# A change to a kernel

A Trainium2 kernel in raw Bass. Each change is traced through the code before it is run; then its result is given, and at the end why.

## The inputs

From the reference program:

~~~python
D_MODEL = 2048
BATCH = 1
SEQ = 256
DEPTH = 1
CHUNK = 64
D_MIX = D_MODEL
HEAD_DIM = 128
D_A = D_MIX // 2
D_B = D_MIX - D_A
H_A = D_A // HEAD_DIM
H_B = D_B // HEAD_DIM
LEFT_CHUNKS = 8
BAND = (LEFT_CHUNKS + 1) * CHUNK
MAX_REL = 128
IDX_H = 16
IDX_D = 64
TOPK_MAX = 256
Q_BLOCK = 128
EPS = 1e-6
SPLIT_SIZES = [D_A, D_A, D_A, D_A, D_B, D_B, D_B, D_B, IDX_H * IDX_D, IDX_D, IDX_H]
D_IN = sum(SPLIT_SIZES)
kernel_name = "hybrid_chunked_relpos_dsa_block"
_drawn_inputs = setup_inputs
def setup_inputs(seed: int = 0) -> dict:
    key = jax.random.key(seed)
    kx, kg, kin, krb, kout, kf = jax.random.split(key, 6)
    x = jax.random.normal(kx, (BATCH, SEQ, D_MODEL), jnp.float32)
    norm_gain = 1.0 + 0.01 * jax.random.normal(kg, (DEPTH, D_MODEL), jnp.float32)
    w_in = jax.random.normal(kin, (DEPTH, D_MODEL, D_IN), jnp.float32) * (D_MODEL ** -0.5)
    rel_bias = 0.5 * jax.random.normal(krb, (DEPTH, H_A, 2 * MAX_REL + 1), jnp.float32)
    w_out = jax.random.normal(kout, (DEPTH, D_MIX, D_MODEL), jnp.float32) * (D_MIX ** -0.5)
    final_gain = 1.0 + 0.01 * jax.random.normal(kf, (D_MODEL,), jnp.float32)
    return {"x": x, "norm_gain": norm_gain, "w_in": w_in, "rel_bias": rel_bias,
            "w_out": w_out, "final_gain": final_gain}
def setup_inputs(seed=0):
    import zlib
    import numpy as np
    out = dict(_drawn_inputs(seed))
    spreads = {}
    factors = {}
    for name, (base, spread) in spreads.items():
        noise = np.random.default_rng([zlib.crc32(name.encode()), seed]).standard_normal(out[name].shape)
        drawn = base * np.exp(spread * noise) if base else spread * noise
        out[name] = __import__('jax').numpy.asarray(drawn.astype(out[name].dtype))
    for name, factor in factors.items():
        out[name] = (out[name] * factor).astype(out[name].dtype)
    return out
~~~

## The kernel

This version passes the check below. Parts that the changes do not touch are left out, as marked.

~~~python
import concourse.bass as bass
from concourse import mybir
from contextlib import ExitStack
P = 128
D = 2048
T = 256
TM = T // P
KT = D // P
CB = 512
HD = 128
HEADS = 8
CHUNK = 64
MAX_REL = 128
IDX_H, IDX_D = 16, 64
TOP = 64
EPS = 1e-6
NARROW = IDX_D + IDX_H
WIDE = CB + NARROW
WIDE_STEP = 640
PART = 320
REST = WIDE - PART
V_REST = CB - PART
QT = T - CHUNK
assert TOP == CHUNK
QK_SCALE = HD ** -0.5
IDX_SCALE = IDX_H ** -0.5 * IDX_D ** -0.5
BIG = 1e30
MASKED = -1e30
NOT_ADMITTED = -1e38
TAKEN = -3e38
G_WIDE, G_QI, G_INDEX, G_VB, G_VA, G_QKA, G_GATE, G_OUT, G_END = 1, 2, 3, 8, 9, 10, 14, 18, 22
ROW_VB, VA_FIRST, ROW_VA = 6, 8, 9
# ... lines 33 to 39 stand in the diff
    ALU = mybir.AluOpType
    ACT = mybir.ActivationFunctionType
    AX = mybir.AxisListType
    ds = bass.ds
    with ExitStack() as ctx:
        def sb(name, shape, dt=f32):
            return ctx.enter_context(nc.sbuf_tensor(name, shape, dt))
        def pb(name, shape):
            return ctx.enter_context(nc.psum_tensor(name, shape, f32))
        def sem(name):
            return ctx.enter_context(nc.semaphore(name))
        raw_slots = sb("raw_slots", [P, RING, UK * WIDE])
        hi_slots = sb("hi_slots", [P, RING, UK * WIDE_STEP], f32r)
        lo_slots = sb("lo_slots", [P, RING, UK * WIDE_STEP], f32r)
        w_raw = raw_slots[:, :, 0:UK * CB]
        w_hi = hi_slots[:, :, 0:UK * CB].rearrange("p r (k c) -> p r k c", k=UK)
        w_lo = lo_slots[:, :, 0:UK * CB].rearrange("p r (k c) -> p r k c", k=UK)
# ... lines 57 to 59 left out
        a_hi, a_lo = acts[:, :, 0, :], acts[:, :, 1, :]
# ... lines 61 to 80 left out
        dist1 = sb("dist1", [P, T])
# ... lines 82 to 85 left out
        ones_mat = sb("ones_mat", [P, P])
        rk = sb("rk", [P, T])
# ... lines 88 to 92 left out
        ones = sb("ones", [P, 1])
# ... lines 94 to 103 left out
        z = sb("z", [P, TM, CB])
        gate = z[:, :, :].rearrange("p h (f t) -> p h f t", f=2)
        ident = sb("ident", [P, P])
        gain = sb("gain", [P, KT])
        fgain = sb("fgain", [P, D])
        ssq = sb("ssq", [P, TM])
        rstd = sb("rstd", [P, TM])
        zsq = sb("zsq", [P, TM, 4])
        zpart = sb("zpart", [P, TM])
        zrstd = sb("zrstd", [P, TM])
        xT_land = qk[:, :, :].rearrange("p c t -> p (c t)").rearrange("p (k t) -> p k t", k=KT)
        acc = pb("acc", [P, 4 * CB])
        aux = [pb(f"aux{i}", [P, CB]) for i in range(4)]
        w_landed = [sem(f"w_landed{s}") for s in range(RING)]
        hi_done = sem("hi_done")
# ... lines 119 to 125 stand in the diff
        row_landed = sem("row_landed")
        fgain_landed = sem("fgain_landed")
        ext_ready = sem("ext_ready")
        ext_stored = sem("ext_stored")
        bias_landed = sem("bias_landed")
        res_landed = sem("res_landed")
        out_landed = sem("out_landed")
        zeroed = sem("zeroed")
        cleared = sem("cleared")
        patterned = sem("patterned")
        a0_done = sem("a0_done")
        ahi_done = sem("ahi_done")
        alo_done = sem("alo_done")
        half_hi = sem("half_hi")
# ... lines 140 to 145 stand in the diff
        w_scaled = sem("w_scaled")
        kit_done = sem("kit_done")
        aux_read = [sem(f"aux{i}_read") for i in range(4)]
        v_hi_done = sem("v_hi_done")
        acc_out = [sem("acc0_out"), sem("acc1_out")]
        feat_out = sem("feat_out")
        low_out = sem("low_out")
# ... lines 153 to 207 left out
        v0_hi_flat, v0_lo_flat, v1_flat = (flat(t[:, :, :]) for t in (v0_hi, v0_lo, v1))
        o_flat = o[:, :, :, :].rearrange("p b m c -> p (b m c)")
        x_square = o_flat.rearrange("p (u c) -> p u c", u=UNITS)
        x_sum = x_square[:, 0, :]
        bias_back = o_flat[:, D:2 * D].rearrange("p (h k) -> p h k", h=HEADS)
        w_hi4 = hi_slots[:, :, 0:UK * CB].rearrange("p r (k c) -> p r k c", k=2 * UK)
        w_lo4 = lo_slots[:, :, 0:UK * CB].rearrange("p r (k c) -> p r k c", k=2 * UK)
        raw_wide = raw_slots[:, :, :].rearrange("p r (k c) -> p r k c", k=UK)
        hi_wide, lo_wide = (t[:, :, :].rearrange("p r (k c) -> p r k c", k=UK) for t in (hi_slots, lo_slots))
        nhi_flat, nlo_flat = parts_hi[:, :], parts_lo[:, :]
        ki_hi, ki_both = nhi_flat[:, 0:2 * T], nhi_flat[:, 4 * T:5 * T]
        qi_twice = (nhi_flat[:, 2 * T:2 * T + 2 * QT], nlo_flat[:, 0:2 * QT])
        qi_lo = nlo_flat[:, 2 * T:2 * T + 2 * QT]
        rows = (slice(0, IDX_D), slice(IDX_D, P))
        k_hi, k_lo = (t[:, 0:2 * T].rearrange("p (h t) -> p h t", h=2) for t in (nhi_flat, nlo_flat))
        q_hi, q_lo = (t[:, 2 * T:2 * T + 2 * P].rearrange("p (h t) -> p h t", h=2) for t in (nhi_flat, nlo_flat))
# ... lines 224 to 229 stand in the diff
                        (1, slice(2 * CB, 1408)))
        SCALAR_PART = slice(1408, D)
        V_COLUMNS = (slice(0, PART), slice(PART, CB))
        block = ctx.enter_context(nc.Block())
        @block.sync
        def _(sp):
            def load(u, src):
                sp.dma_start(w_raw[:, u % RING, :], src).then_inc(w_landed[u % RING], 16)
            def load_features(u, rows):
                half, j = u // 4, u % 4
# ... lines 240 to 266 stand in the diff
                    load_features(u, w_blocks[ds(row, 1), :, :, :].rearrange("o u p c -> p (o u) c"))
            def token_block(g, row):
                for u in range(UNITS):
                    sp.wait_ge(lo_done, g * UNITS + (u - RING + 1))
                    load(u, w_blocks[ds(row, 1), u, :, :].rearrange("o p c -> (o p) c"))
            with sp.Fori(G_QI, G_VB) as g:
                feature_block(g, g - G_QI)
            with sp.Fori(G_VB, G_VA) as g:
                token_block(g, g - (G_VB - ROW_VB - 1))
            token_block(G_VA, ROW_VA)
            with sp.Fori(G_QKA, G_OUT) as g:
                feature_block(g, g)
            with sp.Fori(G_OUT, G_END) as g:
                for u in range(UNITS):
                    sp.wait_ge(lo_done, g * UNITS + (u - RING + 1))
                    load(u, wo_blocks[ds(g - G_OUT, 1), u, :, :].rearrange("o p c -> (o p) c"))
            for n, (m, c) in enumerate(VECTOR_PARTS):
                sp.wait_ge(vector_scaled, n + 1)
                sp.dma_start(out[m * P:m * P + P, c], z_gain[:, m, c]).then_inc(out_landed, 16)
            sp.wait_ge(out_landed, 16 * (len(VECTOR_PARTS) + 1))
        @block.gpsimd
        def _(pool):
            pool.dma_start(gain[:, :], norm_gain).then_inc(gain_landed, 16)
            nc.gpsimd.memset(ident[:, :], 0.0).then_inc(cleared, 1)
            nc.gpsimd.memset(ones[:, :], 1.0).then_inc(cleared, 1)
            nc.gpsimd.memset(ones_mat[:, :], 1.0).then_inc(cleared, 1)
            for h in range(HEADS):
                nc.gpsimd.memset(neg_slope[:, h:h + 1], -(2.0 ** (-8.0 * (h + 1) / HEADS))).then_inc(cleared, 1)
            pool.wait_ge(cleared, 3 + HEADS)
# ... lines 296 to 299 left out
            pool.wait_ge(xT_landed[UNITS - 1], 16)
# ... lines 301 to 303 left out
            def split_q(i):
                pool.wait_ge(feat_out, i + 1)
                for h in range(2):
                    nc.gpsimd.tensor_tensor(qi_twice[h][rows[h], :], qiT[rows[h], i, :],
                                            ones[rows[h], :].broadcast_to((IDX_D, 2 * QT)),
                                            ALU.mult).then_inc(qhi_done, 1)
# ... lines 310 to 312 left out
                for h in range(2):
                    nc.gpsimd.tensor_tensor(qi_lo[rows[h], :], qiT[rows[h], i, :],
                                            qi_twice[h][rows[h], :].bitcast(f32), ALU.subtract).then_inc(qnow_ready, 1)
            split_q(0)
            pool.wait_ge(ext_stored, 16)
            pool.wait_ge(summed, UNITS)
# ... lines 319 to 325 left out
            pool.wait_ge(scored, HEADS)
            pool.dma_start(x_flat.rearrange("p (m d) -> p m d", m=TM), x).then_inc(res_landed, 16)
        @block.tensor
        def _(pe):
            def mm3(dst, k, m, hi, lo, start, stop):
                t = slice(m * P, m * P + P)
                nc.tensor.matmul(dst, a_hi[:, k, t], hi, start=start, stop=False)
                nc.tensor.matmul(dst, a_hi[:, k, t], lo, start=False, stop=False)
                return nc.tensor.matmul(dst, a_lo[:, k, t], hi, start=False, stop=stop)
            def unit(g, u):
                pe.wait_ge(lo_done, g * UNITS + (u + 1))
                for kk in range(UK):
                    k = u * UK + kk
                    for m in range(TM):
                        dst = acc[:, ds((g % 2) * (TM * CB) + m * CB, CB)]
                        last = mm3(dst, k, m, w_hi[:, u % RING, kk, :], w_lo[:, u % RING, kk, :],
                                   k == 0, k == KT - 1)
                last.then_inc(mm_done, 1)
# ... lines 344 to 346 left out
            def feature_unit(g, u, start_token=0):
# ... lines 348 to 351 left out
                pe.wait_ge(lo_done, g * UNITS + (u + 1))
                for q in range(2 * UK):
                    k = 2 * (4 * (j // 2) + q) + j % 2
                    for f in range(2):
                        bank = (2 * pair + f) * CB
                        whole = acc[:, bank:bank + 2 * n].rearrange("p (x t) -> p x t", x=2)
                        nc.tensor.matmul(whole, w_hi4[:, u % RING, q, f * HD:f * HD + HD], acts[:, k, :, tokens],
                                         start=(k == 0), stop=False)
                    for f in range(2):
                        bank = (2 * pair + f) * CB
                        last = nc.tensor.matmul(acc[:, bank:bank + n], w_lo4[:, u % RING, q, f * HD:f * HD + HD],
                                                a_hi[:, k, tokens], start=False, stop=(k == KT - 1))
                last.then_inc(mm_done, 1)
            zeros = flat(ki_bd[:, :, :])[:, 0:CB - HD // 2]
            pe.wait_ge(zeroed, 1)
            for m in range(TM):
                nc.tensor.matmul(acc[:, m * CB:m * CB + P], ki_bd[:, 0, 0:P], ki_bd[:, 0, 0:P], start=True, stop=True)
            pe.wait_ge(zeroed, 3)
# ... lines 370 to 436 stand in the diff
                    both_out(2)
                feature_unit(G_QI, u, CHUNK)
                if u == 5:
                    pe.wait_ge(patterned, 1)
                    pe.wait_ge(aux_read[1], 1)
                    for m in range(TM):
                        last = nc.tensor.transpose(aux[0][:, m * P:m * P + P], ki_nat[:, m, :], ident[:, :])
                    last.then_inc(kit_done, 1)
            def index_late(i, c):
# ... lines 446 to 449 left out
                pe.wait_ge(aux_read[0], 2 * i + (AUX0_INDEX + c))
                t1 = slice(P + c * P, P + c * P + P)
                nc.tensor.matmul(aux[0][:, :], qi_lo[:, t1], ki_hi, start=True, stop=False)
# ... lines 453 to 456 left out
            def index_early(i):
                pe.wait_ge(aux_read[1], i + AUX1_INDEX)
# ... lines 459 to 489 left out
            def score_pair(pair, k_chunk):
                pe.wait_ge(q_staged, pair + 1)
                pe.wait_ge(aux_read[0], pair + AUX0_PAIRS)
                pe.wait_ge(aux_read[1], pair + AUX1_PAIRS)
# ... lines 494 to 503 left out
            def transpose_pair(pair):
                pe.wait_ge(normed, pair + 1)
                pe.wait_ge(aux_read[2], pair + AUX23_PAIRS)
# ... lines 507 to 513 left out
            def value_pair(pair):
                pe.wait_ge(aux_read[1], pair + (AUX1_PAIRS + 1))
                pe.wait_ge(aux_read[2], pair + (AUX23_PAIRS + 1))
                pe.wait_ge(aux_read[3], pair + AUX23_PAIRS)
# ... lines 518 to 521 left out
                for h, c in enumerate(heads):
                    dst = aux[3][:, h * T:h * T + T]
# ... lines 524 to 562 left out
            for u in range(UNITS - RING):
                unit(g, u)
            for m in range(TM):
                for u in range(UNITS - RING, UNITS):
                    pe.wait_ge(lo_done, g * UNITS + (u + 1))
                    for kk in range(UK):
                        k = u * UK + kk
                        bank = ((g % 2) * TM + m) * CB
                        last = mm3(acc[:, bank:bank + CB], k, m, w_hi[:, u % RING, kk, :], w_lo[:, u % RING, kk, :],
                                   False, k == KT - 1)
                last.then_inc(tail_done, 1)
        @block.scalar
        def _(act):
            def split_hi(g, c):
                u = c % UNITS
                s = u % RING
                act.wait_ge(w_landed[s], g * (16 * UNITS // RING) + 16 * (c // RING + 1))
# ... lines 580 to 590 stand in the diff
                nc.scalar.activation(dst, acc[:, ds((g % 2) * (TM * CB), CB)], ACT.Copy,
                                     scale=rstd[:, 0:1]).then_inc(v_hi_done, 1)
            def features_low(g, half, early, n=T):
                pair = half
                act.wait_ge(mm_done, g * UNITS + (4 * half + 4))
                if not (isinstance(g, int) and g == G_QI):
                    act.wait_ge(feat_out, feature_use(g, half, early) - 1)
                parts = acc[:, 2 * pair * CB:2 * pair * CB + 2 * CB].rearrange("p (f c) -> p f c", f=2)
                nc.scalar.activation(low[:, half, :, 0:n], parts[:, :, n:2 * n], ACT.Copy).then_inc(low_out, 1)
            act.dma_start(xT_land[:, 0, :], xT[:, 0, :]).then_inc(xT0_landed, 16)
            nc.scalar.preload_act_table(ACT.Exp)
            def a_part(k):
                nc.scalar.activation(a_hi[:, k, :], xT_land[:, k, :], ACT.Copy,
                                     scale=gain[:, k:k + 1]).then_inc(ahi_done, 1)
# ... lines 605 to 650 stand in the diff
            for c, src in zip(V_COLUMNS, (acc[:, 2 * CB:2 * CB + PART], aux[0][:, 0:V_REST])):
                last = nc.scalar.activation(v0_hi_flat[:, c], src, ACT.Copy, scale=rstd[:, 0:1])
            last.then_inc(v_hi_done, 1)
            for c in range(4, 8):
                split_hi(G_QI, c)
                if c == 6:
                    features_low(G_QI, 0, 1, QT)
            split_hi(G_QI, 8)
            split_hi(G_QI, 9)
            act.wait_ge(aux_read[0], 1)
            nc.scalar.activation(ki_hi, flat(ki_bd[:, :, :]), ACT.Copy).then_inc(khi_done, 1)
            nc.scalar.activation(ki_both[rows[0], :], ki_bd[rows[0], 0, :], ACT.Copy).then_inc(kboth_done, 1)
# ... lines 663 to 667 left out
            def late_relu(i, c):
                act.wait_ge(iscored, 2 * i + (c + 1))
                act.wait_ge(isum_done, 2 * i + (c + 1))
                nc.scalar.activation(flat(relu1[:, :, :]), aux[0][:, :], ACT.Relu).then_inc(aux_read[0], 1)
            def early_relu(i):
                act.wait_ge(iscored0, i + 1)
                act.wait_ge(isum0_done, i + 1)
                nc.scalar.activation(flat(relu0[:, :, :]), aux[1][:, 0:2 * P], ACT.Relu).then_inc(aux_read[1], 1)
# ... lines 676 to 704 left out
            def stage_q(q_chunk, k_chunk, keys):
# ... lines 706 to 710 left out
                nc.scalar.activation(k_hi, k_tile, ACT.Copy).then_inc(q_staged, 1)
# ... lines 712 to 714 left out
            def exps(pair, rated):
                for t, p in enumerate((p1, p0)):
                    act.wait_ge(max_done, 2 * pair + (t + 1))
                    for h in range(2):
                        if rated:
                            last = nc.scalar.activation(p[:, h, :], p[:, h, :], ACT.Exp, bias=neg_top[:, t, h:h + 1],
                                                        scale=q_rate[:, 1 - t:2 - t], accum_out=p_sum[:, t, h:h + 1])
# ... lines 722 to 725 left out
            def pT_out(pair):
                act.wait_ge(pt_done, pair + 1)
                nc.scalar.activation(pT_hi, aux[2][:, :], ACT.Copy).then_inc(pt_hi_done, 1)
                nc.scalar.activation(flat(pT1[:, :, :]), aux[1][:, 0:2 * P], ACT.Copy).then_inc(aux_read[1], 1)
            def output(pair):
                act.wait_ge(pv_done, pair + 1)
                nc.scalar.activation(o_flat[:, ds(pair * 2 * T, 2 * T)], aux[3][:, :], ACT.Copy,
                                     scale=0.5).then_inc(aux_read[3], 1)
# ... lines 734 to 752 left out
            def tanh_gate(i, half):
                act.wait_ge(gate_rated, 2 * i + (half + 1))
                nc.scalar.activation(t_gate[:, half, :], z[:, half, :], ACT.Tanh, scale=0.5).then_inc(tanh_done, 1)
# ... lines 756 to 776 left out
            def y_hi(q):
                act.wait_ge(y_done, q + 1)
                act.wait_ge(mm_done, (G_OUT - 1) * UNITS + (6 if q < 4 else 8))
                nc.scalar.activation(a_hi[:, UK * q:UK * q + UK, :],
                                     o_flat[:, q * 2 * T:(q + 1) * 2 * T].rearrange("p (k t) -> p k t", k=UK),
                                     ACT.Copy).then_inc(yhi_done, 1)
# ... lines 783 to 816 left out
            for m in range(TM):
                square(3, m)
                act.wait_ge(zsq_done, 7 + m)
                nc.scalar.activation(zrstd[:, m:m + 1], zsq[:, m, 3:4], ACT.Sqrt, bias=zpart[:, m:m + 1],
                                     scale=1.0 / D).then_inc(fin_std, 1)
            act.wait_ge(fin_rstd, 2)
            act.wait_ge(zg_done, 8)
            nc.scalar.activation(z_gain[:, 1, SCALAR_PART], z_gain[:, 1, SCALAR_PART], ACT.Copy,
                                 scale=zrstd[:, 1:2]).then_inc(scalar_scaled, 1)
# ... lines 826 to 828 left out
        def _(dve):
            def split_lo(g, c):
                s = c % RING
                dve.wait_ge(hi_done, g * UNITS + (c + 1))
                nc.vector.tensor_tensor(lo_slots[:, s, 0:UK * CB], w_raw[:, s, :], hi_slots[:, s, 0:UK * CB].bitcast(f32),
                                        ALU.subtract).then_inc(lo_done, 1)
            def block_out(g, n, columns):
                dve.wait_ge(mm_done, g * UNITS + UNITS)
                nc.vector.tensor_scalar(v1_flat[:, columns], acc[:, ds((g % 2) * (TM * CB) + CB, CB)], rstd[:, 1:2],
                                        None, ALU.mult).then_inc(acc_out[1], 1)
                dve.wait_ge(v_hi_done, n)
                nc.vector.scalar_tensor_tensor(v0_lo_flat[:, columns], acc[:, ds((g % 2) * (TM * CB), CB)],
                                               rstd[:, 0:1], v0_hi_flat[:, columns].bitcast(f32), ALU.mult,
                                               ALU.subtract).then_inc(acc_out[0], 1)
            def queries_out(g, half, c):
# ... lines 844 to 849 left out
                nc.vector.tensor_tensor(late, parts[:, :, CHUNK:QT], low[:, half, :, CHUNK:QT],
                                        ALU.add).then_inc(feat_out, 1)
            def features_out(g, half, early, dst, count=None):
# ... lines 853 to 855 left out
                nc.vector.tensor_tensor(dst, parts[:, :, 0:T], low[:, half, :, :], ALU.add).then_inc(feat_out, 1)
                if count is not None:
                    dve.wait_ge(feat_out, count)
                    nc.vector.tensor_tensor(dst, dst, rk[:, :].unsqueeze(1).broadcast_to((P, 2, T)),
                                            ALU.mult).then_inc(keys_out, 1)
# ... lines 861 to 867 left out
            nc.vector.tensor_scalar(a_hi[:, 0, :], xT_land[:, 0, :], gain[:, 0:1], None, ALU.mult).then_inc(a0_done, 1)
            def a_part(k):
                if k == 0:
                    dve.wait_ge(a0_done, 1)
                else:
                    dve.wait_ge(ahi_done, k)
                nc.vector.scalar_tensor_tensor(a_lo[:, k, :], xT_land[:, k, :], gain[:, k:k + 1],
                                               a_hi[:, k, :].bitcast(f32), ALU.mult,
                                               ALU.subtract).then_inc(alo_done, 1)
# ... lines 877 to 924 stand in the diff
            nc.vector.tensor_scalar(q_rate[:, :], rstd[:, :], QK_SCALE, None, ALU.mult).then_inc(rated, 1)
            nc.vector.scalar_tensor_tensor(idx_rate[:, :], rstd[:, :], IDX_SCALE, rstd[:, :], ALU.mult,
# ... lines 927 to 934 stand in the diff
            last_bias = bias_ext[:, 2 * MAX_REL:2 * MAX_REL + 1]
            nc.vector.tensor_copy(bias_ext[:, 2 * MAX_REL + 1:3 * P],
                                  last_bias.broadcast_to((HEADS, P - 1))).then_inc(ext_ready, 1)
            for c in range(4):
                split_lo(G_QI, c)
            dve.wait_ge(mm_done, G_WIDE * UNITS + UNITS)
            nc.vector.tensor_scalar(v1_flat[:, V_COLUMNS[0]], acc[:, 3 * CB:3 * CB + PART], rstd[:, 1:2], None,
                                    ALU.mult).then_inc(acc_out[1], 1)
            nc.vector.tensor_scalar(v1_flat[:, V_COLUMNS[1]], aux[1][:, 0:V_REST], rstd[:, 1:2], None, ALU.mult)
            dve.wait_ge(v_hi_done, 2)
            nc.vector.scalar_tensor_tensor(v0_lo_flat[:, V_COLUMNS[0]], acc[:, 2 * CB:2 * CB + PART], rstd[:, 0:1],
                                           v0_hi_flat[:, V_COLUMNS[0]].bitcast(f32), ALU.mult,
                                           ALU.subtract).then_inc(acc_out[0], 1)
            nc.vector.scalar_tensor_tensor(v0_lo_flat[:, V_COLUMNS[1]], aux[0][:, 0:V_REST], rstd[:, 0:1],
                                           v0_hi_flat[:, V_COLUMNS[1]].bitcast(f32), ALU.mult, ALU.subtract)
            split_lo(G_QI, 4)
            nc.vector.tensor_scalar(w_early[:, :], aux[0][:, V_REST + IDX_D:REST], idx_rate[:, 0:1], None,
                                    ALU.mult).then_inc(w_scaled, 1)
# ... lines 953 to 957 left out
            last.then_inc(aux_read[1], 1)
# ... lines 959 to 971 left out
            nc.vector.tensor_copy(ki_bd[IDX_D:P, 1, :], aux[0][IDX_D:P, 0:T]).then_inc(aux_read[0], 1)
# ... lines 973 to 976 left out
            nc.vector.tensor_tensor(ki_both[rows[1], :], ki_bd[rows[1], 1, :], ki_hi[rows[1], T:2 * T].bitcast(f32),
                                    ALU.subtract).then_inc(klo_done, 1)
            split_lo(G_QI, 12)
            split_lo(G_QI, 13)
            for i in range(4):
# ... lines 982 to 989 left out
                def late_sum(c):
                    dve.wait_ge(aux_read[0], 2 * i + (AUX0_INDEX + c + 1))
                    dve.wait_ge(isum_done, 2 * i + (c + 1))
                    for h in range(2):
# ... lines 994 to 996 left out
                        nc.vector.scalar_tensor_tensor(
                            iscore1[:, :], relu1[:, h, :], w_idx1[:, head:head + 1], iscore1[:, :],
                            ALU.mult, ALU.add).then_inc((isum_step, isum_done)[h], 1)
                def early_sum():
                    dve.wait_ge(aux_read[1], i + (AUX1_INDEX + 1))
                    dve.wait_ge(isum0_done, i + 1)
                    for h in range(2):
                        if h == 1:
                            dve.wait_ge(isum0_step, i + 1)
                        nc.vector.scalar_tensor_tensor(
                            iscore0[:, :], relu0[:, h, :], w_idx0[:, i, h:h + 1], iscore0[:, :],
                            ALU.mult, ALU.add).then_inc((isum0_step, isum0_done)[h], 1)
# ... lines 1009 to 1028 left out
            nc.vector.tensor_tensor(iscore0[HALF:P, :], iscore0[HALF:P, :], i_half[HALF:P, :],
                                    ALU.add).then_inc(top_step, 1)
# ... lines 1031 to 1071 left out
            for h in (0, HEADS // 2):
                nc.vector.tensor_copy(bias[:, h:h + HEADS // 2, :],
                                      bias_back[:, h:h + HEADS // 2, ::-1]).then_inc(bias_turned, 1)
# ... lines 1075 to 1077 left out
            def stage_rest(q_chunk, k_chunk, pair):
# ... lines 1079 to 1082 left out
                nc.vector.tensor_tensor(k_lo, k_tile, k_hi.bitcast(f32), ALU.subtract).then_inc(qk_rest, 1)
# ... lines 1084 to 1087 left out
            for d, score in ((dist1, iscore1), (dist0, iscore0)):
                nc.vector.tensor_scalar(d[:, :], score[:, :], TAKEN, BIG, ALU.not_equal,
                                        ALU.mult).then_inc(pen_step, 1)
            dve.wait_ge(pen_step, 3)
            nc.vector.tensor_tensor(dist1[:, :], dist1[:, :], dist[:, :], ALU.add).then_inc(pen_step, 1)
            nc.vector.tensor_tensor(dist0[:, :], dist0[:, :], dist[:, P:T], ALU.add).then_inc(pen_step, 1)
            dve.wait_ge(pen_step, 5)
            dve.wait_ge(rated, 3)
            for d, m in ((dist1, 1), (dist0, 0)):
                nc.vector.tensor_scalar(d[:, :], d[:, :], q_unit[:, m:m + 1], None, ALU.mult).then_inc(pen_step, 1)
            dve.wait_ge(bias_masked, 1)
            dve.wait_ge(pen_step, 7)
            dve.wait_ge(cleared, 3 + HEADS)
# ... lines 1101 to 1283 left out
~~~

## The check

Each version is built for the chip and then run in the instruction-level simulator with its race detector on. The run must end, and the outputs must be finite and agree with the reference within bounds. A version can fail by a data race, a semaphore race, a deadlock, NaN or inf, wrong values, a read of memory that it has not written, or a refusal by the build. The simulator fills memory that was never written with NaN and refuses most reads of bytes that still belong to an earlier tile.

## Change 1, to the kernel above

~~~diff
--- before.py
+++ after.py
@@ -33,7 +33,12 @@
 UK = 2
 UNITS = KT // UK
 RING = 4
-HALVED = 4
+PAIRED = 4
+HALVED = 2
+PLAIN, BROAD = 0, 1
+STARTS = ([(kind, u) for u in range(PAIRED) for kind in (PLAIN, BROAD)] +
+          [(kind, u) for kind in (PLAIN, BROAD) for u in range(PAIRED, UNITS)])
+PLAIN_END = STARTS.index((PLAIN, UNITS - 1)) + 1
 def hybrid_block(nc, xT, x, norm_gain, w_blocks, w_narrow, rel_bias, wo_blocks, final_gain, out):
     f32 = mybir.dt.float32
     f32r = mybir.dt.float32r
@@ -119,7 +124,7 @@
         lo_done = sem("lo_done")
         mm_done = sem("mm_done")
         xT0_landed = sem("xT0_landed")
-        half_landed = [sem(f"half_landed{u}") for u in range(HALVED)]
+        half_landed = [sem(f"half_landed{p}") for p in range(2 * HALVED)]
         xT_landed = [sem(f"xT_landed{c}") for c in range(UNITS)]
         nw_landed = [sem(f"nw_landed{s}") for s in range(RING)]
         gain_landed = sem("gain_landed")
@@ -140,6 +145,7 @@
         half_lo = sem("half_lo")
         squared = sem("squared")
         summed = sem("summed")
+        diag_step = sem("diag_step")
         ssq_made = sem("ssq_made")
         std_done = sem("std_done")
         rstd_done = sem("rstd_done")
@@ -224,6 +230,8 @@
         pT_hi, pT_lo = (t[:, 2 * T + 2 * P:2 * T + 2 * P + 2 * T] for t in (nhi_flat, nlo_flat))
         def feature_use(g, half, early):
             return 2 * g + (half - 2 * G_QI if early else half - 8)
+        def narrow_loads(p):
+            return sum(kind == BROAD and q % RING == p % RING for q, (kind, _) in enumerate(STARTS[:p + 1]))
         def token_count(g):
             return g - (G_OUT - 5)
         VECTOR_PARTS = ((0, slice(0, D // 2)), (0, slice(D // 2, D)), (1, slice(0, CB)), (1, slice(CB, 2 * CB)),
@@ -240,27 +248,37 @@
                 c = (j % 2) * CB + half * T
                 sp.dma_start(w_raw[:, u % RING, :].rearrange("p (q c) -> p q c", q=4),
                              rows[:, 4 * (j // 2):4 * (j // 2) + 4, c:c + T]).then_inc(w_landed[u % RING], 16)
+            def load_narrow(p, u):
+                sp.dma_start(raw_wide[:, p % RING, :, CB:WIDE],
+                             w_narrow[:, u * UK * NARROW:(u + 1) * UK * NARROW].rearrange("p (k c) -> p k c", k=UK)
+                             ).then_inc(nw_landed[p % RING], 16)
+            def load_xT(u):
+                k = slice(UK * u, UK * u + UK)
+                sp.dma_start(xT_land[:, k, :], xT[:, k, :]).then_inc(xT_landed[u], 16)
             for u in range(HALVED):
-                sp.dma_start(w_raw[:, u, 0:CB], w_blocks[VA_FIRST, u, :, 0:CB]).then_inc(half_landed[u], 16)
-                if u == 0:
-                    sp.dma_start(xT_land[:, 1, :], xT[:, 1, :]).then_inc(xT_landed[0], 16)
-                sp.dma_start(w_raw[:, u, CB:2 * CB], w_blocks[VA_FIRST, u, :, CB:2 * CB]).then_inc(w_landed[u], 16)
-                k = slice(UK * (u + 1), UK * (u + 2))
-                sp.dma_start(xT_land[:, k, :], xT[:, k, :]).then_inc(xT_landed[u + 1], 16)
-            for u in range(HALVED, UNITS):
-                sp.wait_ge(lo_done, u - RING + 1)
-                load(u, w_blocks[VA_FIRST, u, :, :])
-                if u + 1 < UNITS:
-                    k = slice(UK * (u + 1), UK * (u + 2))
-                    sp.dma_start(xT_land[:, k, :], xT[:, k, :]).then_inc(xT_landed[u + 1], 16)
-            for u in range(UNITS):
-                s = u % RING
-                sp.wait_ge(lo_done, G_WIDE * UNITS + (u - RING + 1))
-                sp.dma_start(raw_wide[:, s, :, CB:WIDE],
-                             w_narrow[:, u * UK * NARROW:(u + 1) * UK * NARROW].rearrange("p (k c) -> p k c", k=UK)
-                             ).then_inc(nw_landed[s], 16)
-                sp.dma_start(raw_wide[:, s, :, 0:CB],
-                             w_blocks[ROW_VB, u, :, :].rearrange("p (k c) -> p k c", k=UK)).then_inc(w_landed[s], 16)
+                for kk in range(UK):
+                    c = slice(kk * CB, kk * CB + CB)
+                    landed = half_landed if kk == 0 else w_landed
+                    if u == 0 and kk == 1:
+                        sp.dma_start(xT_land[:, 1, :], xT[:, 1, :]).then_inc(xT_landed[0], 16)
+                    sp.dma_start(w_raw[:, 2 * u, c], w_blocks[VA_FIRST, u, :, c]).then_inc(landed[2 * u], 16)
+                    if kk == 0:
+                        load_narrow(2 * u + 1, u)
+                    sp.dma_start(raw_wide[:, 2 * u + 1, kk, 0:CB],
+                                 w_blocks[ROW_VB, u, :, c]).then_inc(landed[2 * u + 1], 16)
+                load_xT(u + 1)
+            for p, (kind, u) in enumerate(STARTS):
+                if p >= 2 * HALVED:
+                    sp.wait_ge(lo_done, p - RING + 1)
+                    if kind == PLAIN:
+                        load(p, w_blocks[VA_FIRST, u, :, :])
+                        if u + 1 < UNITS:
+                            load_xT(u + 1)
+                    else:
+                        load_narrow(p, u)
+                        sp.dma_start(raw_wide[:, p % RING, :, 0:CB],
+                                     w_blocks[ROW_VB, u, :, :].rearrange("p (k c) -> p k c", k=UK)
+                                     ).then_inc(w_landed[p % RING], 16)
             def feature_block(g, row):
                 for u in range(UNITS):
                     sp.wait_ge(lo_done, g * UNITS + (u - RING + 1))
@@ -370,67 +388,52 @@
             for m in range(TM):
                 nc.tensor.matmul(acc[:, m * CB:m * CB + CB - HD // 2], ki_bd[:, 0, 0:P], zeros,
                                  start=True, stop=True)
-            def first_k(a, w, start):
+            def plain_pass(p, k, a, w, start=False, stop=False):
+                c = slice((k % UK) * CB, (k % UK) * CB + CB)
                 for m in range(TM):
-                    nc.tensor.matmul(acc[:, m * CB:m * CB + CB], a[:, 0, m * P:m * P + P], w[:, 0, 0, :],
-                                     start=start, stop=False)
-            pe.wait_ge(a0_done, 1)
-            pe.wait_ge(half_hi, 1)
-            first_k(a_hi, w_hi, True)
-            pe.wait_ge(alo_done, 1)
-            first_k(a_lo, w_hi, False)
-            pe.wait_ge(half_lo, 1)
-            first_k(a_hi, w_lo, False)
-            def early_k(k, a, w):
+                    last = nc.tensor.matmul(acc[:, m * CB:m * CB + CB], a[:, k, m * P:m * P + P], w[:, p % RING, c],
+                                            start=start, stop=stop)
+                return last
+            def broad_pass(p, k, a, w, start=False, stop=False):
+                c = (k % UK) * WIDE_STEP
                 for m in range(TM):
-                    last = nc.tensor.matmul(acc[:, m * CB:m * CB + CB], a[:, k, m * P:m * P + P],
-                                            w[:, k // UK, k % UK, :], start=False, stop=False)
+                    t = slice(m * P, m * P + P)
+                    nc.tensor.matmul(acc[:, (TM + m) * CB:(TM + m) * CB + PART], a[:, k, t],
+                                     w[:, p % RING, c:c + PART], start=start, stop=stop)
+                    last = nc.tensor.matmul(aux[m][:, 0:REST], a[:, k, t], w[:, p % RING, c + PART:c + WIDE],
+                                            start=start, stop=stop)
                 return last
-            for k in range(1, 2 * UK):
-                pe.wait_ge(ahi_done, k)
-                pe.wait_ge((half_hi, hi_done)[k % UK], k // UK + 1)
-                early_k(k, a_hi, w_hi)
-                pe.wait_ge(alo_done, k + 1)
-                early_k(k, a_lo, w_hi)
-                pe.wait_ge((half_lo, lo_done)[k % UK], k // UK + 1)
-                last = early_k(k, a_hi, w_lo)
-                if k % UK == UK - 1:
-                    last.then_inc(mm_done, 1)
-            for u in range(2, HALVED):
+            for u in range(HALVED):
                 for kk in range(UK):
                     k = u * UK + kk
-                    pe.wait_ge(alo_done, k + 1)
-                    pe.wait_ge((half_lo, lo_done)[kk], u + 1)
-                    for m in range(TM):
-                        last = mm3(acc[:, m * CB:m * CB + CB], k, m, w_hi[:, u, kk, :], w_lo[:, u, kk, :],
-                                   False, False)
-                last.then_inc(mm_done, 1)
-            for u in range(HALVED, UNITS):
-                pe.wait_ge(alo_done, UK * u + UK)
-                unit(0, u)
-            def wide_unit(g, u):
-                pe.wait_ge(lo_done, g * UNITS + (u + 1))
-                for kk in range(UK):
-                    k = u * UK + kk
-                    for m in range(TM):
-                        t = slice(m * P, m * P + P)
-                        for dst, c in ((acc[:, ((g % 2) * TM + m) * CB:((g % 2) * TM + m) * CB + PART], slice(0, PART)),
-                                       (aux[m][:, 0:REST], slice(PART, WIDE))):
-                            hi, lo = hi_wide[:, u % RING, kk, c], lo_wide[:, u % RING, kk, c]
-                            nc.tensor.matmul(dst, a_hi[:, k, t], hi, start=(k == 0), stop=False)
-                            nc.tensor.matmul(dst, a_hi[:, k, t], lo, start=False, stop=False)
-                            last = nc.tensor.matmul(dst, a_lo[:, k, t], hi, start=False, stop=(k == KT - 1))
-                last.then_inc(mm_done, 1)
-            for u in range(3):
-                wide_unit(G_WIDE, u)
-            pe.wait_ge(cleared, 3 + HEADS)
-            pe.wait_ge(summed, UNITS)
-            nc.tensor.matmul(aux[2][:, 0:T], ones_mat[:, :], x_sum[:, 0:T], start=True, stop=True)
-            for m in range(TM):
-                last = nc.tensor.matmul(aux[3][:, m:m + 1], x_sum[:, m * P:m * P + P], ones[:, :], start=True, stop=True)
-            last.then_inc(ssq_made, 1)
-            for u in range(3, UNITS):
-                wide_unit(G_WIDE, u)
+                    for p, a_pass in ((2 * u, plain_pass), (2 * u + 1, broad_pass)):
+                        if k == 0:
+                            pe.wait_ge(a0_done, 1)
+                        else:
+                            pe.wait_ge(ahi_done, k)
+                        pe.wait_ge((half_hi, hi_done)[kk], p + 1)
+                        a_pass(p, k, a_hi, hi_slots, start=(k == 0))
+                        pe.wait_ge(alo_done, k + 1)
+                        a_pass(p, k, a_lo, hi_slots)
+                        pe.wait_ge((half_lo, lo_done)[kk], p + 1)
+                        last = a_pass(p, k, a_hi, lo_slots)
+                        if kk == UK - 1:
+                            last.then_inc(mm_done, 1)
+            for p, (kind, u) in enumerate(STARTS):
+                if p >= 2 * HALVED:
+                    a_pass = (plain_pass, broad_pass)[kind]
+                    pe.wait_ge(alo_done, UK * u + UK)
+                    pe.wait_ge(lo_done, p + 1)
+                    for k in range(UK * u, UK * u + UK):
+                        a_pass(p, k, a_hi, hi_slots)
+                        a_pass(p, k, a_hi, lo_slots)
+                        last = a_pass(p, k, a_lo, hi_slots, stop=(k == KT - 1))
+                    last.then_inc(mm_done, 1)
+                if p == PLAIN_END - 1:
+                    pe.wait_ge(cleared, 3 + HEADS)
+                    pe.wait_ge(summed, UNITS)
+                    nc.tensor.matmul(aux[2][:, 0:T], ones_mat[:, :], x_sum[:, 0:T], start=True,
+                                     stop=True).then_inc(ssq_made, 1)
             both_out(1)
             for u in range(UNITS):
                 if u == 4:
@@ -580,11 +583,11 @@
                 if not (isinstance(g, int) and g * UNITS + c < RING):
                     act.wait_ge(mm_done, g * UNITS + (c - RING + 1))
                 nc.scalar.activation(hi_slots[:, s, 0:UK * CB], w_raw[:, s, :], ACT.Copy).then_inc(hi_done, 1)
-            def split_hi_wide(u):
-                s = u % RING
-                act.wait_ge(w_landed[s], G_WIDE * (16 * UNITS // RING) + 16 * (u // RING + 1))
-                act.wait_ge(nw_landed[s], 16 * (u // RING + 1))
-                act.wait_ge(mm_done, G_WIDE * UNITS + (u - RING + 1))
+            def split_hi_wide(p):
+                s = p % RING
+                act.wait_ge(w_landed[s], 16 * (p // RING + 1))
+                act.wait_ge(nw_landed[s], 16 * narrow_loads(p))
+                act.wait_ge(mm_done, p - RING + 1)
                 nc.scalar.activation(hi_wide[:, s, :, 0:WIDE], raw_wide[:, s, :, :], ACT.Copy).then_inc(hi_done, 1)
             def block_out(g, dst):
                 act.wait_ge(mm_done, g * UNITS + UNITS)
@@ -605,46 +608,45 @@
             for u in range(HALVED):
                 for kk in range(UK):
                     k = u * UK + kk
+                    landed = (half_landed, w_landed)[kk]
                     if k == 1:
                         act.wait_ge(gain_landed, 16)
                     if k == 1 or (k > 0 and kk == 0):
                         act.wait_ge(xT_landed[u], 16)
                     if k > 0:
                         a_part(k)
-                    act.wait_ge((half_landed, w_landed)[kk][u], 16)
-                    nc.scalar.activation(w_hi[:, u, kk, :], w_raw[:, u, kk * CB:kk * CB + CB],
+                    act.wait_ge(landed[2 * u], 16)
+                    nc.scalar.activation(w_hi[:, 2 * u, kk, :], w_raw[:, 2 * u, kk * CB:kk * CB + CB],
                                          ACT.Copy).then_inc((half_hi, hi_done)[kk], 1)
-            for u in range(HALVED, UNITS):
-                act.wait_ge(xT_landed[u], 16)
-                for k in range(UK * u, UK * u + UK):
-                    a_part(k)
-                split_hi(0, u)
+                    if kk == 0:
+                        act.wait_ge(nw_landed[2 * u + 1], 16)
+                    act.wait_ge(landed[2 * u + 1], 16)
+                    nc.scalar.activation(hi_wide[:, 2 * u + 1, kk, 0:WIDE], raw_wide[:, 2 * u + 1, kk, :],
+                                         ACT.Copy).then_inc((half_hi, hi_done)[kk], 1)
             def square_x(u):
                 nc.scalar.activation(x_square[:, u, :], flat(xT_land[:, UK * u:UK * u + UK, :]),
                                      ACT.Square).then_inc(squared, 1)
-            square_x(0)
-            square_x(1)
-            split_hi_wide(0)
-            square_x(2)
-            square_x(3)
-            split_hi_wide(1)
-            square_x(4)
-            square_x(5)
-            square_x(6)
-            split_hi_wide(2)
-            square_x(7)
-            for u in range(3, 6):
-                split_hi_wide(u)
-            nc.scalar.preload_act_table(ACT.Sqrt)
-            act.wait_ge(aux_read[3], 1)
+            for p, (kind, u) in enumerate(STARTS):
+                if p >= 2 * HALVED:
+                    if kind == PLAIN:
+                        act.wait_ge(xT_landed[u], 16)
+                        for k in range(UK * u, UK * u + UK):
+                            a_part(k)
+                        split_hi(0, p)
+                    else:
+                        split_hi_wide(p)
+                    if p - 2 * HALVED < UNITS:
+                        square_x(p - 2 * HALVED)
+                if p == len(STARTS) - 2:
+                    nc.scalar.preload_act_table(ACT.Sqrt)
+            act.wait_ge(diag_step, 2)
             nc.scalar.activation(rstd[:, :], ssq[:, :], ACT.Sqrt).then_inc(std_done, 1)
-            act.wait_ge(aux_read[2], 1)
             nc.scalar.activation(rk[:, :], rk[:, :], ACT.Sqrt).then_inc(std_done, 1)
-            split_hi_wide(6)
+            act.wait_ge(rstd_done, 1)
+            act.wait_ge(mm_done, PLAIN_END)
+            nc.scalar.activation(v0_hi_flat[:, 2 * CB:3 * CB], acc[:, 0:CB], ACT.Copy,
+                                 scale=rstd[:, 0:1]).then_inc(v_hi_done, 1)
             nc.scalar.preload_act_table(ACT.Exp)
-            act.wait_ge(rstd_done, 1)
-            block_out(0, v0_hi_flat[:, 2 * CB:3 * CB])
-            split_hi_wide(7)
             for c in range(4):
                 split_hi(G_QI, c)
             act.wait_ge(mm_done, G_WIDE * UNITS + UNITS)
@@ -877,48 +879,50 @@
             for u in range(HALVED):
                 for kk in range(UK):
                     a_part(u * UK + kk)
-                    dve.wait_ge((half_hi, hi_done)[kk], u + 1)
-                    nc.vector.tensor_tensor(w_lo[:, u, kk, :], w_raw[:, u, kk * CB:kk * CB + CB],
-                                            w_hi[:, u, kk, :].bitcast(f32),
+                    dve.wait_ge((half_hi, hi_done)[kk], 2 * u + 1)
+                    nc.vector.tensor_tensor(w_lo[:, 2 * u, kk, :], w_raw[:, 2 * u, kk * CB:kk * CB + CB],
+                                            w_hi[:, 2 * u, kk, :].bitcast(f32),
                                             ALU.subtract).then_inc((half_lo, lo_done)[kk], 1)
-            for u in range(HALVED, UNITS):
-                for k in range(UK * u, UK * u + UK):
-                    a_part(k)
-                split_lo(0, u)
-            def split_lo_wide(u):
-                s = u % RING
-                dve.wait_ge(hi_done, G_WIDE * UNITS + (u + 1))
+                    dve.wait_ge((half_hi, hi_done)[kk], 2 * u + 2)
+                    nc.vector.tensor_tensor(lo_wide[:, 2 * u + 1, kk, 0:WIDE], raw_wide[:, 2 * u + 1, kk, :],
+                                            hi_wide[:, 2 * u + 1, kk, 0:WIDE].bitcast(f32),
+                                            ALU.subtract).then_inc((half_lo, lo_done)[kk], 1)
+            def split_lo_wide(p):
+                s = p % RING
+                dve.wait_ge(hi_done, p + 1)
                 nc.vector.tensor_tensor(lo_wide[:, s, :, 0:WIDE], raw_wide[:, s, :, :],
                                         hi_wide[:, s, :, 0:WIDE].bitcast(f32), ALU.subtract).then_inc(lo_done, 1)
+            def add_square(u):
+                dve.wait_ge(squared, u + 1)
+                if u > 1:
+                    dve.wait_ge(summed, u - 1)
+                nc.vector.tensor_tensor(x_sum, x_sum, x_square[:, u, :], ALU.add).then_inc(summed, 1)
+            for p, (kind, u) in enumerate(STARTS[:-1]):
+                if p >= 2 * HALVED:
+                    if kind == PLAIN:
+                        for k in range(UK * u, UK * u + UK):
+                            a_part(k)
+                        split_lo(0, p)
+                    else:
+                        split_lo_wide(p)
+                    if 0 < p - 2 * HALVED - 1 < UNITS:
+                        add_square(p - 2 * HALVED - 1)
+            dve.wait_ge(summed, UNITS - 1)
+            nc.vector.tensor_tensor(x_sum[:, 0:T], x_sum[:, 0:T], x_sum[:, T:2 * T], ALU.add).then_inc(summed, 1)
             nc.vector.memset(iscore1[:, :], 0.0).then_inc(isum_done, 1)
             nc.vector.memset(iscore0[:, :], 0.0).then_inc(isum0_done, 1)
             dve.wait_ge(patterned, 2)
             nc.vector.scalar_tensor_tensor(dist[:, :], dist[:, :], -1.0, dist[:, :], ALU.mult,
                                            ALU.max).then_inc(pen_step, 1)
-            def add_square(u):
-                dve.wait_ge(squared, u + 1)
-                if u > 1:
-                    dve.wait_ge(summed, u - 1)
-                nc.vector.tensor_tensor(x_sum, x_sum, x_square[:, u, :], ALU.add).then_inc(summed, 1)
-            split_lo_wide(0)
-            for u in range(1, 4):
-                add_square(u)
-            split_lo_wide(1)
-            add_square(4)
-            add_square(5)
-            split_lo_wide(2)
-            add_square(6)
-            split_lo_wide(3)
-            add_square(7)
-            dve.wait_ge(summed, UNITS - 1)
-            nc.vector.tensor_tensor(x_sum[:, 0:T], x_sum[:, 0:T], x_sum[:, T:2 * T], ALU.add).then_inc(summed, 1)
-            split_lo_wide(4)
-            split_lo_wide(5)
             dve.wait_ge(ssq_made, 1)
-            nc.vector.tensor_scalar(ssq[:, :], aux[3][:, 0:TM], 1.0 / D, EPS, ALU.mult,
-                                    ALU.add).then_inc(aux_read[3], 1)
             nc.vector.tensor_scalar(rk[:, :], aux[2][:, 0:T], 1.0 / D, EPS, ALU.mult, ALU.add).then_inc(aux_read[2], 1)
-            split_lo_wide(6)
+            dve.wait_ge(aux_read[2], 1)
+            own = dist1[:, :].rearrange("p (m t) -> p m t", m=TM)
+            nc.vector.tensor_tensor(own, rk[:, :].rearrange("p (m t) -> p m t", m=TM),
+                                    ident[:, :].unsqueeze(1).broadcast_to((P, TM, P)), ALU.mult).then_inc(diag_step, 1)
+            dve.wait_ge(diag_step, 1)
+            nc.vector.tensor_reduce(ssq[:, :], own, AX.X, ALU.add).then_inc(diag_step, 1)
+            split_lo_wide(len(STARTS) - 1)
             dve.wait_ge(std_done, 1)
             nc.vector.reciprocal(rstd[:, :], rstd[:, :]).then_inc(rstd_done, 1)
             dve.wait_ge(rstd_done, 1)
@@ -927,8 +931,8 @@
                                            ALU.mult).then_inc(rated, 1)
             dve.wait_ge(rated, 2)
             nc.vector.reciprocal(q_unit[:, :], q_rate[:, :]).then_inc(rated, 1)
+            dve.wait_ge(mm_done, PLAIN_END)
             block_out(0, 1, slice(2 * CB, 3 * CB))
-            split_lo_wide(7)
             dve.wait_ge(std_done, 2)
             nc.vector.reciprocal(rk[:, :], rk[:, :]).then_inc(rk_made, 1)
             dve.wait_ge(row_landed, 16)
~~~

### Trace

1. The hunks, in order.
- Constants: `PAIRED = 4`, `HALVED = 2`, the `STARTS` list and `PLAIN_END`.
- Semaphores: `half_landed` is now indexed by slot, and `diag_step` is new. `narrow_loads` is a new count.
- SP: plain and broad loads are interleaved in ring slots `p % RING`, with `load_narrow` and `load_xT`.
- PE: `plain_pass` (acc banks 0, 1) and `broad_pass` (acc banks 2, 3 and aux 0, 1) are interleaved. The aux[2] sum matmul stays, and the two aux[3] column matmuls go.
- ACT: the split order, the squares, both square roots and the v0 high copy move.
- DVE: the low splits follow `STARTS`. `ssq` now comes from `rk` times `ident` through `dist1`. The read of aux[3], with its `aux_read[3]` increment, goes.

2. `STARTS` by hand: p0 (plain,0), p1 (broad,0), p2 (plain,1), p3 (broad,1), p4 (plain,2), p5 (broad,2), p6 (plain,3), p7 (broad,3), p8..p11 plain 4..7, p12..p15 broad 4..7. `PLAIN_END` is 12 and the length is 16, which keeps the totals of the two old blocks. Each slot gets four w_landed increments of 16, so 64 in all; G_QI's wait of 2*32 + 16 = 80 still matches the fifth load.

3. Are the narrow counts right? Slot 1 has broad p1, p5, p13; slot 3 has p3, p7, p15; slot 0 has p12; slot 2 has p14. `narrow_loads(5)` is 2 and `narrow_loads(12)` is 1. These equal the `load_narrow` increments on each `nw_landed`.

4. Layout. Plain weights occupy columns 0..1023 at step 512, and `plain_pass` reads `(k % UK) * CB`. Broad weights use step 640, and `broad_pass` reads c..c+320 and c+320..c+592. `REST` is 272, which fits a bank. Written and read columns agree.

5. First trips of the halved part. ACT waits `landed[0]`, writes hi p0, waits `nw_landed[1]` and `landed[1]`, then writes hi p1. `half_hi` goes 1, 2; at kk = 1 `hi_done` goes 1, 2. DVE waits 2u+1 and 2u+2, and PE waits `p + 1`. For p3 all these values are 4. `mm_done` is 4 when p3's second half ends.

6. Slot reuse at p4: SP waits `lo_done` 1, ACT waits `mm_done` 1, and DVE waits `hi_done` 5. At p12 SP waits `lo_done` 9, the low split of p8 that read slot 0. The low slots are covered as well, because `hi_done` follows ACT's wait on `mm_done`.

7. xT loads: groups 1 and 2 come in the halved loop, and groups 3..7 come with plain units 2..6. Does `square_x(0)` read k = 0 before its landing, since ACT has no printed wait on `xT0_landed`? It follows `split_hi(0, 4)`, which waits `mm_done` 1. PE gave that after `a0_done`, whose producer on DVE already consumed xT_land k = 0. Squares 1..7 follow their own `xT_landed` waits at or before the same p.

8. Sum: `add_square(1..7)` runs at p6..p12, each waiting `squared` u+1. ACT makes squares 0..7 at p4..p11. `summed` reaches 7, then 8 with the last fold.

9. Does PE's `pe.wait_ge(summed, UNITS)` after p11 hang? DVE reaches the fold after p14. The hi splits p12..p14 need `mm_done` 9..11, and PE has given 12. SP's loads need `lo_done` 9..11, given by the plain units. p15 needs `mm_done` 12, also given. No cycle here.

10. New rstd path. aux[2] holds the token sums on all partitions, and rk holds them scaled plus EPS. `own` keeps the diagonal of each 128-column block, so the reduction gives token m*128+p: the old value of `ssq`. `ident` is a new DVE operand: PE uses it after `patterned` 1, and DVE has waited `patterned` 2. `aux_read[2]` 1 and `diag_step` 1 close the DVE read-after-writes. ACT's in-place Sqrt of rk follows `diag_step` 2, so it cannot overtake the diagonal read. The argument order of `tensor_reduce` cannot be compared with another printed call.

11. v0/v1 of row VA: ACT waits `rstd_done` 1 and `mm_done` 12 and reads acc bank 0. DVE waits `mm_done` 12, reads bank 1, then waits `v_hi_done` 1 before bank 0. PE meanwhile writes acc 2, 3 and aux 0, 1. No bank is shared.

12. What goes with the removed aux[3] read? The old lines were `nc.vector.tensor_scalar(ssq[:, :], aux[3][:, 0:TM], ...).then_inc(aux_read[3], 1)` and ACT's `act.wait_ge(aux_read[3], 1)`. The ACT wait is replaced. The increment has no replacement: no added line raises `aux_read[3]`.

13. Who else waits on it? `value_pair` has `pe.wait_ge(aux_read[3], pair + AUX23_PAIRS)`, and it is untouched. The printed raiser left is ACT `output(pair)`, after `act.wait_ge(pv_done, pair + 1)`, which needs value_pair(pair).

14. Can `AUX23_PAIRS` be 0? Its definition is left out, but no hunk alters it. The same constant serves aux[2]: `transpose_pair` waits `pair + AUX23_PAIRS`, and `value_pair` waits one more to see this pair's read of aux[2]. The rk read has already raised `aux_read[2]` once. With 0, value_pair(0)'s wait of 1 would be met by rk alone and would guard nothing about pT. A tight count therefore needs at least 1, the rk read, matched on aux[3] by the ssq read.

15. Values for pair 0 with the constant 1: before the change `aux_read[3]` is 1 from ssq, and the wait of 1 passes. After it, the value is 0. PE blocks in value_pair(0), `pv_done` stays 0, and ACT's output(0) never raises the count. If left-out code raises both semaphores more often before the pairs, the shared constant grows with it and the shortage of one remains. Only a slack count in the old code would hide it.

16. Other removed waits: ACT's `aux_read[2]` wait is implied by `diag_step`. `dist1` as scratch is rewritten later by DVE after `std_done`, which follows `diag_step` 2. No printed Pool line touches it.

17. Weighing: the interleaved start is consistent in slots, counts and ordering. The missing `aux_read[3]` increment leaves the first value_pair waiting on its own consumer, on every schedule. The forecast is a deadlock. The remaining doubt is the unseen value of `AUX23_PAIRS` and any unseen raiser.

Verdict before the run: it deadlocks (chance of passing: 10 in 100).

### Result

The version deadlocked.

~~~text
DeadlockException: Deadlock detected!
simulate(): machine quiescent with 40 timeline(s) still parked — deadlock:
  core 0 I-1728: parked on SemWait { wait: SyncWait { sync_type: semaphore, id: 151, ant_name: Some("aux3_read"), wait_mode: sem_ge_imm, wait_value: Some(1), wait_reg: None }, receive_overhead_ns: 29 }
  core 0 I-434: parked on SemWai
~~~

## Trying a fix

Steps 12, 13 and 15 found it: I-1728 waits for `aux3_read` at 1, likely `value_pair(0)`'s wait. The second entry is cut off. A repair can supply one early increment; the `ssq` reduction, successor of the old raiser, keeps every reader's count unchanged.

~~~diff
--- before.py
+++ after.py
@@ -640,5 +640,5 @@
                 if p == len(STARTS) - 2:
                     nc.scalar.preload_act_table(ACT.Sqrt)
-            act.wait_ge(diag_step, 2)
+            act.wait_ge(aux_read[3], 1)
             nc.scalar.activation(rstd[:, :], ssq[:, :], ACT.Sqrt).then_inc(std_done, 1)
             nc.scalar.activation(rk[:, :], rk[:, :], ACT.Sqrt).then_inc(std_done, 1)
@@ -922,5 +922,5 @@
                                     ident[:, :].unsqueeze(1).broadcast_to((P, TM, P)), ALU.mult).then_inc(diag_step, 1)
             dve.wait_ge(diag_step, 1)
-            nc.vector.tensor_reduce(ssq[:, :], own, AX.X, ALU.add).then_inc(diag_step, 1)
+            nc.vector.tensor_reduce(ssq[:, :], own, AX.X, ALU.add).then_inc(aux_read[3], 1)
             split_lo_wide(len(STARTS) - 1)
             dve.wait_ge(std_done, 1)
~~~

`aux_read[3]` reaches 1 when `ssq` is made, so `value_pair(0)` can start and each `output(pair)` raises the next count. ACT's square roots still follow the reduction, and through it the diagonal read of `rk`; `diag_step` now only needs to reach 1, which DVE awaits. No instruction or buffer is added. What remains is a fault in the stretch after the first pair, which the deadlock would have hidden, or a wrong value seen only in the output. Chance of passing: 91 in 100.

The patched version passed the check.

The run confirms that one early increment was all that was missing, and that neither a second fault nor a wrong value lay behind the deadlock in the simulator; the patched version was not run on a chip. Linking I-1728 to `value_pair(0)` rested on left-out lines. The patch cures the fault. ACT waits for the same reduction as before, so no order is added and no part of the change is given up. The increment no longer marks a read of `aux[3]`; it marks the `ssq` reduction, for which ACT waits, and makes up the count that the later waits include.

## Why change 1 failed

The deciding rule comes from the code: a semaphore count shared across phases must keep every increment that later waits include, or those waits must be lowered to match. Before the change, the `ssq` read of `aux[3]` supplied that increment on DVE, ahead of any pair.

A chip would hang too, not run: the wait cannot be met on any schedule, and the Trainium skill page on debugging hangs names unsatisfiable semaphore waits as a usual cause.

The trace in hindsight. The forecast was right. Step 12 decided it by listing the lost increment, and steps 13 and 15 followed it to its waiter. The counts recompute: `PLAIN_END` is 12, slots 1 and 3 get three narrow loads each, slots 0 and 2 one each, and `summed` ends at 8.

Steps 13 to 15 rested on left-out lines: the value of `AUX23_PAIRS` and any unseen raiser. The deadlock rules out a raiser that would have met the wait, and the pass with one more increment agrees with the shortage of one in step 15. The patched version keeps the interleaved start and the diagonal path, so the doubt about the `tensor_reduce` argument order in step 10 is settled for the check.

To carry over. When a change removes an instruction that raises a semaphore counted across phases, list every later wait on that semaphore and recount its increments, even if the buffer that it guards is no longer used early.
